# Sliding-window attention steps regrouped by KV head: score matmuls, output split, semaphore counts and host-side head order

A Trainium2 kernel in raw Bass, reviewed for correctness before it was run.

## The reference

~~~python
import jax, jax.numpy as jnp
from jax import lax
import numpy as np
D_MODEL = 1024
BATCH = 1
SEQ = 2048
DEPTH = 1
HEAD_DIM = 64
ATT_Q_HEADS = 6
ATT_KV_HEADS = 2
ATT_GROUP = ATT_Q_HEADS // ATT_KV_HEADS
RET_HEADS = 6
POOL_WIDTH = D_MODEL - (ATT_Q_HEADS + RET_HEADS) * HEAD_DIM
POOL_WINDOWS = (2, 4, 8, 16)
POOL_GROUPS = len(POOL_WINDOWS)
POOL_GROUP_WIDTH = POOL_WIDTH // POOL_GROUPS
WINDOW = 128
BLOCK = 128
RET_CHUNK = 128
N_BUCKETS = 32
MAX_DISTANCE = 128
D_FF = 4 * D_MODEL
RMS_EPS = 1e-6
ROPE_BASE = 10000.0
NEG_INF = -1e30
ATT_Q_W = ATT_Q_HEADS * HEAD_DIM
ATT_KV_W = ATT_KV_HEADS * HEAD_DIM
RET_W = RET_HEADS * HEAD_DIM
IN_SIZES = (ATT_Q_W, ATT_KV_W, ATT_KV_W, RET_W, RET_W, RET_W, RET_W, POOL_WIDTH)
IN_WIDTH = sum(IN_SIZES)
SPLIT_POINTS = tuple(int(v) for v in np.cumsum(IN_SIZES)[:-1])
MIX_WIDTH = ATT_Q_W + RET_W + POOL_WIDTH
kernel_name = "hybrid_swa_retention_pool_block"
def rms_norm(x, g):
    xf = x.astype(jnp.float32)
    y = xf * lax.rsqrt(jnp.mean(xf * xf, axis=-1, keepdims=True) + RMS_EPS)
    return (y * g.astype(jnp.float32)).astype(x.dtype)
def t5_bucket(dist):
    max_exact = N_BUCKETS // 2
    n = np.maximum(dist, 0)
    large = max_exact + (np.log(np.maximum(n, 1) / max_exact)
                         / np.log(MAX_DISTANCE / max_exact)
                         * (N_BUCKETS - max_exact)).astype(np.int64)
    large = np.minimum(large, N_BUCKETS - 1)
    return np.where(n < max_exact, n, large).astype(np.int32)
def sliding_window_attention(q, k, v, sinks, rel_bias):
    B, S = q.shape[0], q.shape[1]
    N = S // BLOCK
    qb = q.reshape(B, N, BLOCK, ATT_KV_HEADS, ATT_GROUP, HEAD_DIM)
    kb = k.reshape(B, N, BLOCK, ATT_KV_HEADS, HEAD_DIM)
    vb = v.reshape(B, N, BLOCK, ATT_KV_HEADS, HEAD_DIM)
    def with_prev(t):
        prev = jnp.pad(t, ((0, 0), (1, 0), (0, 0), (0, 0), (0, 0)))[:, :-1]
        return jnp.concatenate([prev, t], axis=2)
    kk, vv = with_prev(kb), with_prev(vb)
    i = np.arange(BLOCK)[:, None]
    j = np.arange(2 * BLOCK)[None, :]
    dist = BLOCK + i - j
    band = (dist >= 0) & (dist < WINDOW)
    in_cur = j >= BLOCK
    blk = jnp.arange(N)[:, None, None]
    valid = jnp.asarray(band)[None] & ((blk > 0) | jnp.asarray(in_cur)[None])
    bias = rel_bias.astype(jnp.float32)[t5_bucket(dist)]
    bias = jnp.transpose(bias, (2, 0, 1)).reshape(ATT_KV_HEADS, ATT_GROUP, BLOCK, 2 * BLOCK)
    scores = jnp.einsum('bnihgd,bnjhd->bnhgij', qb, kk).astype(jnp.float32)
    scores = scores * (HEAD_DIM ** -0.5) + bias
    scores = jnp.where(valid[None, :, None, None], scores, NEG_INF)
    sink = sinks.astype(jnp.float32).reshape(ATT_KV_HEADS, ATT_GROUP)[None, None, :, :, None]
    m = jnp.maximum(scores.max(axis=-1), sink)
    p = jnp.exp(scores - m[..., None])
    denom = p.sum(axis=-1) + jnp.exp(sink - m)
    o = jnp.einsum('bnhgij,bnjhd->bnihgd', p, vv.astype(jnp.float32))
    o = o / jnp.transpose(denom, (0, 1, 4, 2, 3))[..., None]
    return o.reshape(B, S, ATT_Q_W).astype(q.dtype)
def rotary(x, pos):
    inv = 1.0 / (ROPE_BASE ** jnp.linspace(0.0, 1.0, HEAD_DIM // 2, dtype=jnp.float32))
    ang = pos.astype(jnp.float32)[:, None] * inv[None, :]
    cos = jnp.cos(ang)[None, :, None, :]
    sin = jnp.sin(ang)[None, :, None, :]
    xf = x.astype(jnp.float32).reshape(x.shape[:-1] + (HEAD_DIM // 2, 2))
    x1, x2 = xf[..., 0], xf[..., 1]
    return jnp.stack([x1 * cos - x2 * sin, x1 * sin + x2 * cos], axis=-1).reshape(x.shape)
def retention(q, k, v, g):
    B, S = q.shape[0], q.shape[1]
    C = RET_CHUNK
    N = S // C
    H, d = RET_HEADS, HEAD_DIM
    pos = jnp.arange(S)
    qf = rotary(q, pos)
    kf = rotary(k, pos) * (d ** -0.5)
    vf = v.astype(jnp.float32)
    lg = jnp.log(1.0 - 2.0 ** (-5.0 - jnp.arange(H, dtype=jnp.float32)))
    idx = jnp.arange(C, dtype=jnp.float32)
    diff = idx[:, None] - idx[None, :]
    dmask = jnp.where(diff >= 0, jnp.exp(lg[:, None, None] * jnp.maximum(diff, 0.0)), 0.0)
    qc = qf.reshape(B, N, C, H, d)
    kc = kf.reshape(B, N, C, H, d)
    vc = vf.reshape(B, N, C, H, d)
    inner = jnp.einsum('bnihd,bnjhd->bnhij', qc, kc) * dmask
    inner = jnp.einsum('bnhij,bnjhe->bnihe', inner, vc)
    zeta = jnp.exp(lg[:, None] * (C - 1.0 - idx)[None, :])
    U = jnp.einsum('bnjhd,bnjhe,hj->nbhde', kc, vc, zeta)
    g_chunk = jnp.exp(lg * C)[None, :, None, None]
    def step(R, u):
        return R * g_chunk + u, R
    _, R_prev = lax.scan(step, jnp.zeros((B, H, d, d), jnp.float32), U)
    xi = jnp.exp(lg[None, :] * (idx[:, None] + 1.0))
    cross = jnp.einsum('bnihd,nbhde->bnihe', qc, R_prev) * xi[None, None, :, :, None]
    o = inner + cross
    o = o * lax.rsqrt(jnp.mean(o * o, axis=-1, keepdims=True) + RMS_EPS)
    o = o.reshape(B, S, H, d)
    out = jax.nn.silu(g.astype(jnp.float32)) * o
    return out.reshape(B, S, RET_W).astype(q.dtype)
def pool_mixer(u, pool_w, pool_scale):
    B, S = u.shape[0], u.shape[1]
    uf = u.astype(jnp.float32)
    csp = jnp.pad(jnp.cumsum(uf, axis=1), ((0, 0), (1, 0), (0, 0)))
    t = jnp.arange(S)
    groups = []
    for gi, w in enumerate(POOL_WINDOWS):
        sl = slice(gi * POOL_GROUP_WIDTH, (gi + 1) * POOL_GROUP_WIDTH)
        lo = jnp.maximum(t + 1 - w, 0)
        win_sum = csp[:, 1:, sl] - csp[:, lo, sl]
        cnt = (t + 1 - lo).astype(jnp.float32)[None, :, None]
        groups.append(win_sum / cnt - uf[..., sl])
    pooled = jnp.stack(groups, axis=2)
    mixed = jnp.einsum('bsgc,gcd->bsgd', pooled, pool_w.astype(jnp.float32))
    mixed = mixed.reshape(B, S, POOL_WIDTH) * pool_scale.astype(jnp.float32)
    return mixed.astype(u.dtype)
def mixer_sublayer(x, norm_g, w_in, sinks, rel_bias, pool_w, pool_scale, w_out):
    B, S = x.shape[0], x.shape[1]
    h = rms_norm(x, norm_g)
    z = h @ w_in
    qa, ka, va, qr, kr, vr, gr, up = jnp.split(z, SPLIT_POINTS, axis=-1)
    ya = sliding_window_attention(
        qa.reshape(B, S, ATT_Q_HEADS, HEAD_DIM),
        ka.reshape(B, S, ATT_KV_HEADS, HEAD_DIM),
        va.reshape(B, S, ATT_KV_HEADS, HEAD_DIM), sinks, rel_bias)
    yr = retention(qr.reshape(B, S, RET_HEADS, HEAD_DIM),
                   kr.reshape(B, S, RET_HEADS, HEAD_DIM),
                   vr.reshape(B, S, RET_HEADS, HEAD_DIM),
                   gr.reshape(B, S, RET_HEADS, HEAD_DIM))
    yp = pool_mixer(up, pool_w, pool_scale)
    y = jnp.concatenate([ya, yr, yp], axis=-1)
    return x + y @ w_out
def mlp_sublayer(x, norm_g, w_up, w_down):
    h = rms_norm(x, norm_g)
    return x + jnp.square(jax.nn.relu(h @ w_up)) @ w_down
def setup_inputs(seed: int = 0) -> dict:
    key = jax.random.key(seed)
    ks = jax.random.split(key, 12)
    f32 = jnp.float32
    nrm = lambda k, s: jax.random.normal(k, s, dtype=f32)
    return {
        "x": nrm(ks[0], (BATCH, SEQ, D_MODEL)),
        "attn_norm_g": 1.0 + 0.1 * nrm(ks[1], (DEPTH, D_MODEL)),
        "w_in": nrm(ks[2], (DEPTH, D_MODEL, IN_WIDTH)) * D_MODEL ** -0.5,
        "attn_sinks": 0.5 * nrm(ks[3], (DEPTH, ATT_Q_HEADS)),
        "rel_bias": 0.5 * nrm(ks[4], (N_BUCKETS, ATT_Q_HEADS)),
        "pool_w": nrm(ks[5], (DEPTH, POOL_GROUPS, POOL_GROUP_WIDTH, POOL_GROUP_WIDTH)) * POOL_GROUP_WIDTH ** -0.5,
        "pool_scale": 1.0 + 0.1 * nrm(ks[6], (DEPTH, POOL_WIDTH)),
        "w_out": nrm(ks[7], (DEPTH, MIX_WIDTH, D_MODEL)) * MIX_WIDTH ** -0.5,
        "mlp_norm_g": 1.0 + 0.1 * nrm(ks[8], (DEPTH, D_MODEL)),
        "w_up": nrm(ks[9], (DEPTH, D_MODEL, D_FF)) * D_MODEL ** -0.5,
        "w_down": nrm(ks[10], (DEPTH, D_FF, D_MODEL)) * D_FF ** -0.5,
        "final_norm_g": 1.0 + 0.1 * nrm(ks[11], (D_MODEL,)),
    }
def reference(x, attn_norm_g, w_in, attn_sinks, rel_bias, pool_w, pool_scale, w_out,
              mlp_norm_g, w_up, w_down, final_norm_g):
    for layer in range(DEPTH):
        x = mixer_sublayer(x, attn_norm_g[layer], w_in[layer], attn_sinks[layer], rel_bias,
                           pool_w[layer], pool_scale[layer], w_out[layer])
        x = mlp_sublayer(x, mlp_norm_g[layer], w_up[layer], w_down[layer])
    return rms_norm(x, final_norm_g)
_drawn_inputs = setup_inputs
def setup_inputs(seed=0):
    import zlib
    import numpy as np
    out = dict(_drawn_inputs(seed))
    spreads = {}
    factors = {'attn_sinks': 8.0}
    for name, (base, spread) in spreads.items():
        noise = np.random.default_rng([zlib.crc32(name.encode()), seed]).standard_normal(out[name].shape)
        drawn = base * np.exp(spread * noise) if base else spread * noise
        out[name] = __import__('jax').numpy.asarray(drawn.astype(out[name].dtype))
    for name, factor in factors.items():
        out[name] = (out[name] * factor).astype(out[name].dtype)
    return out
~~~

## The kernel before

This version passed the check below.

Parts that the change does not touch are left out, as marked.

~~~python
from contextlib import ExitStack
import numpy as np
import concourse.bass as bass
from concourse import mybir
P = 128
D = 1024
SEQ = 2048
HEAD = 64
NQH, NKV, NRET = 6, 2, 6
GROUP = NQH // NKV
POOLW = 256
WINDOWS = (2, 4, 8, 16)
FF = 4 * D
EPS = 1e-6
NEG = -1e30
NBUCKET = 32
MAXDIST = 128
SCALE = HEAD ** -0.5
C = D // P
QT = 512
NQ = SEQ // QT
NB = QT // P
HT = 1024
NH = SEQ // HT
HB = HT // P
RING = 6
STAGE = 3
NU = 27
NG = FF // (2 * P)
TABW = 2 * NB * HEAD + 32
PADW = 16
F32 = mybir.dt.float32
F32R = mybir.dt.float32r
ALU = mybir.AluOpType
ACT = mybir.ActivationFunctionType
AX = mybir.AxisListType.X
CST = {}
# ... lines 38 to 41 left out
    _at += _width
CSTW = _at
T_GROUP, T_UP1, T_OA, T_OR, NT = 6, 22, 23, 31, 39
def last_tile_of_unit(u):
    if u < 6:
        return u
    if u < 18:
        return T_GROUP + 4 * ((u - 6) // 3) + 3
    return T_UP1 if u == 18 else (T_OR - 1 if u < 22 else NT - 1)
STEP = (((0, 0), (0, 1), (1, 0)), ((1, 1), (1, 2), (0, 2)))
HEAD_ORDER = [3 * g + c for step in STEP for g, c in step]
SLOT = [3, 4, 5, 0, 1, 2] + 2 * [3, 4, 5, 0, 1, 2] + [4, 5, 3, 0, 1, 2, 4, 5, 0]
M_SLOT = (0, 1, 3, 2)
def slot_owner(u):
    same = [v for v in range(min(u, NU)) if SLOT[v] == SLOT[u % NU]]
    if same:
        return True, same[-1]
    return False, max(v for v in range(NU) if SLOT[v] == SLOT[u])
class Events:
    def __init__(self, sem, per, by=1):
# ... lines 62 to 69 left out
def build(nc, x, wmix, wmlp, cst, tab, onehot, gmix, gmlp, gfin, sinks, rel_bias, pool_w, pool_scale, out):
    x2_dram = nc.dram_tensor("x2_dram", (SEQ, D), F32).ap()
    rows_dram = nc.dram_tensor("bias_rows_dram", (NQH, P * 384), F32).ap()
    with ExitStack() as ctx:
        def sb(name, shape, dt=F32, stack=ctx):
            return stack.enter_context(nc.sbuf_tensor(name, shape, dt))
        def ps(name):
            return ctx.enter_context(nc.psum_tensor(name, [P, 512], F32))
        def sem(name):
            return ctx.enter_context(nc.semaphore(name))
# ... lines 80 to 94 left out
        with ExitStack() as mem:
# ... lines 96 to 114 left out
            R = ms("R", [P, 3 * P])
# ... lines 116 to 119 left out
            pscale = ms("pscale", [P, 2])
            poolw = ms("poolw", [P, 2, P])
            pt = ms("pt", [P, 2, 2 * 3 * P])
            rmax = ms("rmax", [P, 2, 3])
            nmax = ms("nmax", [P, 2, 3])
            sde = ms("sde", [P, 2, 3])
            ses = ms("ses", [P, 2, 3])
            rsum = ms("rsum", [P, 2, 3])
            rinv = ms("rinv", [P, 2, 3])
            qk2 = ms("qk", [P, 2, 6 * P])
            junk = ms("junk", [P, D], mybir.dt.bfloat16)
            ss6 = ms("ss6", [P, 6])
            v6 = ms("v6", [P, 6])
            r6 = ms("r6", [P, 6])
            s6 = ms("s6", [P, 6])
            p16 = ms("p16", [P, PADW])
            sc_flat = sc[:, :, :].rearrange("p a b -> p (a b)")
            pt_flat = pt[:, :, :].rearrange("p a b -> p (a b)")
            qkT = sc_flat[:, 0:768]
# ... lines 139 to 190 left out
        xlo_done = Events(sem("xlo_done"), 8)
        whi_done = Events(sem("whi_done"), NU)
        wlo_done = Events(sem("wlo_done"), NU)
        tile_done = Events(sem("tile_done"), NT)
        z_evac = Events(sem("z_evac"), T_OA)
        x2_evac = Events(sem("x2_evac"), NT - T_OA)
        carried = Events(sem("carried"), 5)
        vtr_done = Events(sem("vtr_done"), 1)
        v_evac = Events(sem("v_evac"), 1)
        s_done = Events(sem("s_done"), 24)
        sc_done = Events(sem("sc_done"), 16)
        max_done = Events(sem("max_done"), 8)
        nmax_done = Events(sem("nmax_done"), 8)
        sde_done = Events(sem("sde_done"), 8)
        exp_done = Events(sem("exp_done"), 32)
        den_done = Events(sem("den_done"), 8)
        rinv_done = Events(sem("rinv_done"), 8)
        pn_done = Events(sem("pn_done"), 24)
        ptr_done = Events(sem("ptr_done"), 8)
        pt_evac = Events(sem("pt_evac"), 16)
        o_done = Events(sem("o_done"), 8)
        yAhi_done = Events(sem("yAhi_done"), 16)
        yAlo_done = Events(sem("yAlo_done"), 16)
        rotA_done = Events(sem("rotA_done"), 4)
        rotB_done = Events(sem("rotB_done"), 8)
        qk_done = Events(sem("qk_done"), 4)
        kz_done = Events(sem("kz_done"), 4)
        qktr_done = Events(sem("qktr_done"), 8)
        qkT_evac = Events(sem("qkT_evac"), 8)
        rs_done = Events(sem("rs_done"), 8)
        pm_done = Events(sem("pm_done"), 8)
        ro_done = Events(sem("ro_done"), 4)
# ... lines 223 to 261 left out
        m_wlo = Events(sem("m_wlo"), 4)
        m_up = Events(sem("m_up"), 4)
        m_relu = Events(sem("m_relu"), 4)
        m_rsq = Events(sem("m_rsq"), 4)
        m_uhi = Events(sem("m_uhi"), 4)
        m_ulo = Events(sem("m_ulo"), 4)
        m_down = Events(sem("m_down"), 16)
        m_acc = Events(sem("m_acc"), 16)
        m_fin = Events(sem("m_fin"), HB)
        def out_parts(i):
            (g, c), _, (g_other, c_other) = STEP[i % 2]
            return (slice(0, 2 * P), HEAD * g, slice(c, c + 2)), (slice(2 * P, 3 * P), HEAD * g_other, slice(c_other, c_other + 1))
        def norm_bank(b, j):
            return ((T0, T1), (S0, S1), (dense[1], dense[2]), (OB, T0))[b][j]
        M_NORM_BANK = ((0, 1), (2, 3), (6, 7), (5, 0), (6, 7), (2, 3), (0, 1), (2, 3))
        def m_norm_bank(b, j):
            return bank[M_NORM_BANK[b][j]]
        def cview(name):
            a, b = CST[name]
            return cst[:, a:b]
        zeta = small[:, 0:6]
# ... lines 283 to 297 left out
        def _(sp):
# ... lines 299 to 306 left out
            sp.wait_ge(s_init, 1)
            sp.dma_start(relb[0:NBUCKET, :], rel_bias).then_inc(s_rel, 16)
            sp.dma_start(mhalf[:, :], cview("mhalf")).then_inc(s_ident, 16)
            sp.dma_start(epsc[:, :], cview("eps")).then_inc(s_ident, 16)
            sp.dma_start(ident[:, :], cview("ident")).then_inc(s_ident, 16)
            sp.dma_start(grow[:, :], gmix.to_broadcast([P, D])).then_inc(s_gain, 16)
            for b in range(1, NB):
# ... lines 314 to 318 left out
            sp.dma_start(small[:, 0:20], cst[:, CST["zeta"][0]:CST["invw"][1]]).then_inc(s_const, 16)
            sp.dma_start(sinkb[:, :], sinks.to_broadcast([P, NQH])).then_inc(s_const, 16)
            sp.dma_start(pscale[:, :], pool_scale).then_inc(s_const, 16)
            sp.wait_ge(s_pm, 1)
            for g in range(4):
                a = HEAD * (g % 2)
                sp.dma_start(poolw[a:a + HEAD, g // 2, a:a + HEAD], pool_w[g]).then_inc(s_const, 16)
            sp.wait_ge(s_brow, NQH)
            sp.dma_start(rows_dram.rearrange("h (p m) -> p h m", m=384), rrow).then_inc(s_rowst, 16)
            sp.wait_ge(s_rowst, 16)
# ... lines 329 to 331 left out
            def mixer_loads(q, last):
                sp.wait_ge(qk_done.sem, qk_done.before(q, 3))
                sp.wait_ge(pool16_done.sem, pool16_done.before(q, 7))
                sp.dma_start(tabs[:, :], tab[bass.ds(q * P, P), :]).then_inc(tab_full.sem, 16)
# ... lines 336 to 413 left out
        def _(pool):
# ... lines 415 to 419 left out
            pool.memset(poolw[:, :, :], 0.0).then_inc(s_pm, 1)
            pool.memset(kT[:, :], 0.0).then_inc(s_pm, 1)
            pool.memset(vtok[:, :, :], 0.0).then_inc(s_pm, 1)
            pool.memset(up[:, :, :], 0.0).then_inc(s_pm, 1)
# ... lines 424 to 427 left out
            def split_lo(q, u):
# ... lines 429 to 432 left out
                pool.tensor_tensor(ring_lo[:, s, :], stage[:, u % STAGE, :], ring_hi[:, s, :].bitcast(F32),
                                   ALU.subtract).then_inc(wlo_done.sem, 1)
            def inv_rms(q, n):
                b = n % NB
                pool.wait_ge(sq_done.sem, sq_done.now(q, n))
                pool.tensor_tensor(var[:, b:b + 1], ssum[:, b:b + 1], epsc[:, 0:1], ALU.add).then_inc(var_done.sem, 1)
                pool.wait_ge(var_done.sem, var_done.now(q, n))
                pool.tensor_tensor(rstd[:, b:b + 1], var[:, b:b + 1], mhalf[:, 0:1], ALU.pow).then_inc(rstd_done.sem, 1)
            def inv_rms2(q, b):
                col = bass.ds(q * NB + b, 1)
                pool.wait_ge(sq2_done.sem, sq2_done.now(q, b))
                pool.tensor_tensor(var2[:, col], ssum2[:, col], epsc[:, 0:1], ALU.add).then_inc(var2_done.sem, 1)
                pool.wait_ge(var2_done.sem, var2_done.now(q, b))
                pool.tensor_tensor(rstd2[:, col], var2[:, col], mhalf[:, 0:1], ALU.pow).then_inc(rstd2_done.sem, 1)
            def rot_b(q, b):
                if b == 0:
                    pool.wait_ge(tab_full.sem, tab_full.now(q, 0))
                    pool.wait_ge(z_evac.sem, z_evac.now(q, T_GROUP + 7))
                if b < 2:
                    pool.wait_ge(kz_done.sem, kz_done.before(q, b + 2))
                    pool.wait_ge(qktr_done.sem, qktr_done.before(q, 2 * b + 5))
                else:
                    pool.wait_ge(kz_done.sem, kz_done.now(q, b - 2))
                    pool.wait_ge(qktr_done.sem, qktr_done.now(q, 2 * b - 3))
                src = zt[:, b, 0:768].rearrange("p (h i two) -> p h i two", h=12, two=2)
                dst = qk2[:, b % 2, :].rearrange("p (h i two) -> p h i two", h=12, two=2)
                sn = sin_of(b).rearrange("p (a i two) -> p a i two", a=1, two=2)
                for e in range(2):
                    pool.tensor_tensor(dst[:, :, :, e], src[:, :, :, 1 - e],
                                       sn[:, :, :, e].to_broadcast([P, 12, 32]), ALU.mult).then_inc(rotB_done.sem, 1)
            def kz_of(q, b):
                pool.wait_ge(qk_done.sem, qk_done.now(q, b))
                pool.tensor_tensor(kz_view(b).rearrange("p (h d) -> p h d", h=6),
                                   qk2[:, b % 2, 384:768].rearrange("p (h d) -> p h d", h=6),
                                   zeta.rearrange("p (h a) -> p h a", a=1).to_broadcast([P, 6, HEAD]),
                                   ALU.mult).then_inc(kz_done.sem, 1)
            def decay_state(q, b):
                pool.wait_ge(ro_done.sem, ro_done.now(q, b))
                pool.tensor_tensor(R[:, :], R[:, :], gch[:, :], ALU.mult).then_inc(rg_done.sem, 1)
            def ret_scale(q, b):
                pool.wait_ge(ss6_done.sem, ss6_done.now(q, b))
                pool.tensor_tensor(v6[:, :], ss6[:, :], xi2, ALU.mult).then_inc(v6_done.sem, 1)
                pool.wait_ge(v6_done.sem, v6_done.now(q, 2 * b))
                pool.tensor_tensor(v6[:, :], v6[:, :], epsc[:, 0:6], ALU.add).then_inc(v6_done.sem, 1)
                pool.wait_ge(v6_done.sem, v6_done.now(q, 2 * b + 1))
                pool.tensor_tensor(r6[:, :], v6[:, :], mhalf[:, 0:6], ALU.pow).then_inc(r6_done.sem, 1)
                pool.wait_ge(r6_done.sem, r6_done.now(q, b))
                pool.tensor_tensor(s6[:, :], r6[:, :], xih, ALU.mult).then_inc(s6_done.sem, 1)
            def windows(q, cc):
                if cc == 0:
                    pool.wait_ge(s_done.sem, s_done.now(q, 23))
                    pool.wait_ge(z_evac.sem, z_evac.now(q, T_UP1))
                else:
                    pool.wait_ge(pooled_done.sem, pooled_done.now(q, 1))
                    pool.wait_ge(pool16_done.sem, pool16_done.now(q, 3))
                src, n0 = up[:, cc, :], 1
                for n, step in enumerate((1, 2) if cc == 0 else (1, 2, 4, 8)):
                    dst = win_a if n % 2 == 0 else win_b
                    lo = 2 * step - 1
                    if n:
                        pool.wait_ge(win_done.sem, win_done.now(q, 2 * cc + n - 1))
                    pool.tensor_tensor(dst[:, lo:PADW + QT], src[:, lo:PADW + QT],
                                       src[:, lo - step:PADW + QT - step], ALU.add).then_inc(win_done.sem, 1)
                    src = dst
            def mixer_pool(q, last):
# ... lines 498 to 563 left out
        def _(act):
# ... lines 565 to 604 left out
            def x_hi(q, b):
                for j in range(2):
# ... lines 607 to 610 left out
                    act.activation(hT_hi[:, 4 * j:4 * j + 4, b * P:(b + 1) * P],
                                   norm_bank(b, j)[:, :].rearrange("p (c t) -> p c t", c=4), ACT.Copy).then_inc(xhi_done.sem, 1)
            def evac_T(q, t):
                act.wait_ge(tile_done.sem, tile_done.now(q, t))
# ... lines 615 to 623 left out
                else:
                    act.wait_ge(carried.sem, carried.now(q, 2))
                    dst = up[:, 0 if t == 5 else 1, PADW:PADW + QT]
                act.activation(dst, src, ACT.Copy).then_inc(z_evac.sem, 1)
            def evac_G(q, t):
                act.wait_ge(tile_done.sem, tile_done.now(q, T_GROUP + t))
                g, b = t // 4, t % 4
                act.activation(zt[:, b, 384 * g:384 * g + 384], dense[(T_GROUP + t) % 3][:, 0:384],
                               ACT.Copy).then_inc(z_evac.sem, 1)
            def exps(q, i):
                b, g = i // 2, i % 2
# ... lines 635 to 641 left out
            def evac_pt(q, i):
# ... lines 643 to 645 left out
                    act.wait_ge(o_done.sem, o_done.now(q, i - 2))
                for half in range(2):
                    act.activation(pt[:, k, 384 * half:384 * half + 384], (T0, T1)[half][:, 0:384],
                                   ACT.Copy).then_inc(pt_evac.sem, 1)
            def yA_high(q, i):
                b, g = i // 2, i % 2
                act.wait_ge(o_done.sem, o_done.now(q, i))
                if i == 0:
                    act.wait_ge(tile_done.sem, tile_done.before(q, T_OR - 1))
                for cols, a, chunks in out_parts(i):
                    act.activation(yA_hi[a:a + HEAD, chunks, b * P:(b + 1) * P],
                                   OB[a:a + HEAD, cols].rearrange("p (c t) -> p c t", t=P), ACT.Copy).then_inc(yAhi_done.sem, 1)
            def evac_qkT(q, b):
                for k in range(2):
                    act.wait_ge(qktr_done.sem, qktr_done.now(q, 2 * b + k))
                    if k == 0:
                        if b == 0:
                            act.wait_ge(ptr_done.sem, ptr_done.now(q, 7))
                        else:
                            act.wait_ge(ro_done.sem, ro_done.now(q, b - 1))
                    act.activation(qkT[:, 384 * k:384 * k + 384], (T0, T1)[k][:, 0:384], ACT.Copy).then_inc(qkT_evac.sem, 1)
            def ret_out(q, b):
                act.wait_ge(ro_done.sem, ro_done.now(q, b))
                act.wait_ge(qktr_done.sem, qktr_done.now(q, 2 * b + 1))
                if b:
                    act.wait_ge(ya_done.sem, ya_done.now(q, b - 1))
                    act.wait_ge(gate_done.sem, gate_done.now(q, b - 1))
                act.activation(osb_view(b), OB[:, 0:384], ACT.Copy).then_inc(osb_done.sem, 1)
                if b == 0:
                    act.wait_ge(o_done.sem, o_done.now(q, 7))
                act.activation(sq, OB[:, 0:384], ACT.Square).then_inc(sqr_done.sem, 1)
                act.activation(th, zt[:, b, 1152:1536], ACT.Tanh, scale=0.5).then_inc(th_done.sem, 1)
            def yR_high(q, b):
                act.wait_ge(ytr_done.sem, ytr_done.now(q, b))
                act.activation(hT_hi[:, 0:3, b * P:(b + 1) * P], T0[:, 0:384].rearrange("p (c t) -> p c t", c=3),
                               ACT.Copy).then_inc(yRhi_done.sem, 1)
            def yP_high(q, cc):
                act.wait_ge(mix_done.sem, mix_done.now(q, cc))
                act.activation(hT_hi[:, 3 + cc, :], T1[:, :], ACT.Copy, scale=pscale[:, cc:cc + 1]).then_inc(yPhi_done.sem, 1)
            def mixer_act(q, last):
                for b in range(NB):
# ... lines 687 to 701 left out
                act.wait_ge(carried.sem, carried.now(q, 1))
                act.activation(vtok[:, 1:NB + 1, :], T0[:, :].rearrange("p (b d) -> p b d", b=NB), ACT.Copy).then_inc(v_evac.sem, 1)
                for i in range(8):
                    evac_G(q, 2 * i)
# ... lines 706 to 778 left out
            def up_high(G, t):
# ... lines 780 to 782 left out
                act.activation(u_hi[:, t % 2, 512 * (t // 2):512 * (t // 2) + 512], rsq[:, t % 2, :],
                               ACT.Copy).then_inc(m_uhi.sem, 1)
            def mlp_group_act(G, first=None, last=None):
                m_split_hi(G, 0)
# ... lines 787 to 813 left out
        def _(dve):
# ... lines 815 to 818 left out
            dve.wait_ge(s_rel, 32)
            dve.tensor_copy(relw, relb.rearrange("p (h a) -> p h a", a=1).to_broadcast([NBUCKET + 1, NQH, P])).then_inc(s_relw, 1)
            def x_norm(q, n):
                b = n % NB
# ... lines 823 to 825 left out
            def x_lo(q, b):
                for j in range(2):
                    dve.wait_ge(xhi_done.sem, xhi_done.now(q, 2 * b + j))
                    cols = slice(b * P, (b + 1) * P)
                    dve.tensor_tensor(hT_lo[:, 4 * j:4 * j + 4, cols], norm_bank(b, j)[:, :].rearrange("p (c t) -> p c t", c=4),
                                      hT_hi[:, 4 * j:4 * j + 4, cols].bitcast(F32), ALU.subtract).then_inc(xlo_done.sem, 1)
            def scores(q, i):
                b, g, k = i // 2, i % 2, i % 2
                src = bias0 if b == 0 else bias
                dve.wait_ge(s_done.sem, s_done.now(q, 3 * i + 2))
                if i == 0:
                    dve.wait_ge(xtr_done.sem, xtr_done.now(q, 7))
                    dve.wait_ge(s_bias, 16 * NQH)
                    dve.tensor_copy(bias0[:, :, P:2 * P], bias[:, :, P:2 * P]).then_inc(carried.sem, 1)
                    dve.wait_ge(carried.sem, carried.now(q, 3))
                elif i >= 2:
                    dve.wait_ge(ptr_done.sem, ptr_done.now(q, i - 2))
                bv = src[:, 3 * g:3 * g + 3, :].rearrange("p h m -> p (h m)")
                dve.scalar_tensor_tensor(out=sc[:, k, 0:512], in0=S0[:, :], scalar=SCALE, in1=bv[:, 0:512],
                                         op0=ALU.mult, op1=ALU.add).then_inc(sc_done.sem, 1)
                dve.scalar_tensor_tensor(out=sc[:, k, 512:768], in0=S1[:, 0:256], scalar=SCALE, in1=bv[:, 512:768],
                                         op0=ALU.mult, op1=ALU.add).then_inc(sc_done.sem, 1)
                dve.wait_ge(sc_done.sem, sc_done.now(q, 2 * i + 1))
                dve.tensor_reduce(rmax[:, k, :], sc[:, k, :].rearrange("p (h m) -> p h m", h=3), AX, ALU.max).then_inc(max_done.sem, 1)
# ... lines 850 to 852 left out
                dve.wait_ge(nmax_done.sem, nmax_done.now(q, i))
                dve.tensor_tensor(sde[:, k, :], nmax[:, k, :], sinkb[:, 3 * g:3 * g + 3], ALU.add).then_inc(sde_done.sem, 1)
            def softmax(q, i):
                k = i % 2
                dve.wait_ge(exp_done.sem, exp_done.now(q, 4 * i + 3))
                dve.tensor_tensor(rsum[:, k, :], rsum[:, k, :], ses[:, k, :], ALU.add).then_inc(den_done.sem, 1)
                dve.wait_ge(den_done.sem, den_done.now(q, i))
                dve.reciprocal(rinv[:, k, :], rsum[:, k, :]).then_inc(rinv_done.sem, 1)
                dve.wait_ge(rinv_done.sem, rinv_done.now(q, i))
                for h in range(3):
                    v = sc[:, k, 256 * h:256 * h + 256]
                    dve.tensor_scalar(v, v, rinv[:, k, h:h + 1], None, ALU.mult).then_inc(pn_done.sem, 1)
            def yA_low(q, i):
                b = i // 2
                for k, (cols, a, chunks) in enumerate(out_parts(i)):
                    dve.wait_ge(yAhi_done.sem, yAhi_done.now(q, 2 * i + k))
                    dve.tensor_tensor(yA_lo[a:a + HEAD, chunks, b * P:(b + 1) * P],
                                      OB[a:a + HEAD, cols].rearrange("p (c t) -> p c t", t=P),
                                      yA_hi[a:a + HEAD, chunks, b * P:(b + 1) * P].bitcast(F32), ALU.subtract).then_inc(yAlo_done.sem, 1)
            def rot_a(q, b):
                dve.wait_ge(rotB_done.sem, rotB_done.now(q, 2 * b + 1))
                v = zt[:, b, 0:768].rearrange("p (h d) -> p h d", h=12)
                dve.tensor_tensor(v, v, cos_of(b).rearrange("p (a d) -> p a d", a=1).to_broadcast([P, 12, HEAD]),
                                  ALU.mult).then_inc(rotA_done.sem, 1)
            def rot_add(q, b):
                dve.wait_ge(rotA_done.sem, rotA_done.now(q, b))
                dve.tensor_tensor(qk2[:, b % 2, :], qk2[:, b % 2, :], zt[:, b, 0:768], ALU.add).then_inc(qk_done.sem, 1)
            def decay_scores(q, b):
                for k in range(2):
                    dve.wait_ge(rs_done.sem, rs_done.now(q, 2 * b + k))
                    if b and k == 0:
                        dve.wait_ge(ro_done.sem, ro_done.now(q, b - 1))
                    dve.tensor_tensor(Pm[:, 384 * k:384 * k + 384], (S0, S1)[k][:, 0:384],
                                      cmask[:, 384 * k:384 * k + 384], ALU.mult).then_inc(pm_done.sem, 1)
            def state(q, b):
                dve.wait_ge(ru_done.sem, ru_done.now(q, b))
                dve.wait_ge(rg_done.sem, rg_done.now(q, b))
                for k in range(2):
                    a = HEAD * k
                    rv = R[a:a + HEAD, :].rearrange("p (c two d) -> p c two d", c=3, two=2)[:, :, k, :]
                    uv = S0[a:a + HEAD, 0:384].rearrange("p (c two d) -> p c two d", c=3, two=2)[:, :, k, :]
                    dve.tensor_tensor(rv, uv, rv, ALU.add).then_inc(R_done.sem, 1)
            def ret_sums(q, b):
                dve.wait_ge(sqr_done.sem, sqr_done.now(q, b))
                dve.tensor_reduce(ss6[:, :], sq.rearrange("p (h d) -> p h d", h=6), AX, ALU.add).then_inc(ss6_done.sem, 1)
            def ret_y(q, b):
                dve.wait_ge(th_done.sem, th_done.now(q, b))
                if b:
                    dve.wait_ge(y_done.sem, y_done.now(q, b - 1))
                dve.scalar_tensor_tensor(out=gate, in0=th, scalar=1.0, in1=zt[:, b, 1152:1536],
                                         op0=ALU.add, op1=ALU.mult).then_inc(gate_done.sem, 1)
                dve.wait_ge(s6_done.sem, s6_done.now(q, b))
                dve.wait_ge(osb_done.sem, osb_done.now(q, b))
# ... lines 906 to 913 left out
            def yR_low(q, b):
                dve.wait_ge(yRhi_done.sem, yRhi_done.now(q, b))
                dve.tensor_tensor(hT_lo[:, 0:3, b * P:(b + 1) * P], T0[:, 0:384].rearrange("p (c t) -> p c t", c=3),
                                  hT_hi[:, 0:3, b * P:(b + 1) * P].bitcast(F32), ALU.subtract).then_inc(yRlo_done.sem, 1)
            def pool_first(q, cc):
                if cc == 0:
# ... lines 920 to 923 left out
                for k in range(2):
# ... lines 925 to 930 left out
                    dve.tensor_tensor(pooled[a:a + HEAD, 0:PADW], p16[a:a + HEAD, :], up[a:a + HEAD, cc, PADW:2 * PADW],
                                       ALU.subtract).then_inc(pool16_done.sem, 1)
            def pool_rest(q, cc):
                if cc == 0:
# ... lines 935 to 1121 left out
        def _(pe):
# ... lines 1123 to 1145 left out
            def norm_transposes(q, b):
                pe.wait_ge(xn_done.sem, xn_done.now(q, b))
                for j in range(2):
# ... lines 1149 to 1165 left out
                    last.then_inc(xtr_done.sem, 1)
            def proj_part(t, cols):
                s = SLOT[t if t < 6 else 18]
                wh = ring_hi[:, s, :].rearrange("p (c n) -> p c n", c=C)
# ... lines 1170 to 1172 left out
            def proj_T(q, t):
                pe.wait_ge(wlo_done.sem, wlo_done.now(q, t if t < 6 else 18))
                free_bank(q, t)
                proj_part(t, slice(0, QT)).then_inc(tile_done.sem, 1)
            def proj_first(q, half):
                if half == 0:
# ... lines 1179 to 1190 left out
                wh = ring_hi[:, s:s + 3, :].rearrange("p s (c n) -> p c s n", c=C)
                wl = ring_lo[:, s:s + 3, :].rearrange("p s (c n) -> p c s n", c=C)
                tok = slice(b * P, (b + 1) * P)
                three(dense[(T_GROUP + t) % 3][:, 0:384].rearrange("p (s n) -> p s n", s=3),
                      [(hT_hi[:, c, tok], hT_lo[:, c, tok], wh[:, c], wl[:, c]) for c in range(C)]).then_inc(tile_done.sem, 1)
            def out_tile(q, n):
                b, half = (n % 8) // 2, n % 2
                tok, cols = slice(b * P, (b + 1) * P), slice(512 * half, 512 * half + 512)
                if n < 8:
                    pe.wait_ge(yAlo_done.sem, yAlo_done.now(q, 4 * b + 3))
                    srcs = [(yA_hi[:, m, tok], yA_lo[:, m, tok], 19 + m) for m in range(3)]
                else:
                    pe.wait_ge(yRlo_done.sem, yRlo_done.now(q, b))
                    srcs = [(hT_hi[:, m, tok], hT_lo[:, m, tok], 22 + m) for m in range(5)]
                free_bank(q, T_OA + n)
                dst = dense[(T_OA + n) % 3][:, :]
                pairs = [(ah, al, ring_hi[:, SLOT[u], cols], ring_lo[:, SLOT[u], cols]) for ah, al, u in srcs]
                if n == 0:
                    pe.wait_ge(wlo_done.sem, wlo_done.now(q, 21))
# ... lines 1210 to 1212 left out
                else:
                    three(dst, pairs).then_inc(tile_done.sem, 1)
            def out_tile_8_rest(q):
                dst = dense[(T_OA + 8) % 3][:, :]
                pairs = [(hT_hi[:, m, 0:P], hT_lo[:, m, 0:P], ring_hi[:, SLOT[22 + m], 0:512], ring_lo[:, SLOT[22 + m], 0:512])
                         for m in (3, 4)]
                pe.wait_ge(wlo_done.sem, wlo_done.now(q, 25))
                pe.wait_ge(yPlo_done.sem, yPlo_done.now(q, 1))
                three(dst, pairs[0:1], first=False, final=False)
                pe.wait_ge(wlo_done.sem, wlo_done.now(q, 26))
                three(dst, pairs[1:2], first=False).then_inc(tile_done.sem, 1)
            def att_scores(q, i):
                b = i // 2
                if i == 0:
                    pe.wait_ge(z_evac.sem, z_evac.now(q, 3))
                    pe.wait_ge(xlo_done.sem, xlo_done.now(q, 7))
                else:
                    pe.wait_ge(sc_done.sem, sc_done.now(q, 2 * i - 1))
                for h in (0, 2, 1):
                    g, c = STEP[i % 2][h]
                    a = HEAD * g
                    dst = S0[:, 256 * h:256 * h + 256] if h < 2 else S1[:, 0:256]
                    pe.matmul(dst, qT[a:a + HEAD, c, b * P:(b + 1) * P], kT[a:a + HEAD, b * P:(b + 2) * P],
                              start=True, stop=True).then_inc(s_done.sem, 1)
            def att_transposes(q, i):
                k = i % 2
                pe.wait_ge(pn_done.sem, pn_done.now(q, 3 * i + 2))
                if i == 0:
                    pe.wait_ge(v_evac.sem, v_evac.now(q, 0))
                    pe.wait_ge(xlo_done.sem, xlo_done.now(q, 7))
                else:
                    pe.wait_ge(pt_evac.sem, pt_evac.now(q, 2 * i - 1))
                for half in range(2):
                    for h in range(3):
                        last = pe.transpose((T0, T1)[half][:, h * P:(h + 1) * P],
                                            sc[:, k, 256 * h + P * half:256 * h + P * half + P], ident[:, :])
                last.then_inc(ptr_done.sem, 1)
            def att_out(q, i):
                b, k = i // 2, i % 2
                pe.wait_ge(pt_evac.sem, pt_evac.now(q, 2 * i + 1))
                if i:
                    pe.wait_ge(yAlo_done.sem, yAlo_done.now(q, 2 * i - 1))
                else:
                    pe.wait_ge(sqr_done.sem, sqr_done.before(q, 3))
                    pe.wait_ge(osb_done.sem, osb_done.before(q, 3))
                    pe.wait_ge(v_evac.sem, v_evac.now(q, 0))
                for half in range(2):
                    last = pe.matmul(OB[:, 0:384], vtok[:, b + half, :], pt[:, k, 384 * half:384 * half + 384],
                                     start=(half == 0), stop=(half == 1))
                last.then_inc(o_done.sem, 1)
            def qk_transposes(q, b):
                pe.wait_ge(qk_done.sem, qk_done.now(q, b))
                if b == 0:
                    pe.wait_ge(pt_evac.sem, pt_evac.now(q, 15))
                elif b == 1:
                    pe.wait_ge(qkT_evac.sem, qkT_evac.now(q, 1))
                else:
                    pe.wait_ge(yRlo_done.sem, yRlo_done.now(q, b - 2))
                    pe.wait_ge(yPlo_done.sem, yPlo_done.now(q, b - 2))
                for k in range(2):
                    for c in range(3):
                        last = pe.transpose((T0, T1)[k][:, c * P:(c + 1) * P], qk2[:, b % 2, 384 * k + c * P:384 * k + (c + 1) * P], ident[:, :])
                    last.then_inc(qktr_done.sem, 1)
            def ret_scores(q, b):
                pe.wait_ge(qkT_evac.sem, qkT_evac.now(q, 2 * b + 1))
                if b:
                    pe.wait_ge(R_done.sem, R_done.now(q, 2 * b - 1))
                    pe.wait_ge(pm_done.sem, pm_done.now(q, 2 * b - 1))
                else:
                    pe.wait_ge(sc_done.sem, sc_done.now(q, 15))
                for h in range(6):
# ... lines 1284 to 1287 left out
                    if c == 2:
                        last.then_inc(rs_done.sem, 1)
            def ret_outs(q, b):
                pe.wait_ge(pm_done.sem, pm_done.now(q, 2 * b + 1))
                if b:
                    pe.wait_ge(R_done.sem, R_done.now(q, 2 * b - 1))
                    pe.wait_ge(sqr_done.sem, sqr_done.now(q, b - 1))
                else:
                    pe.wait_ge(R_done.sem, R_done.before(q, 7))
                    pe.wait_ge(yAlo_done.sem, yAlo_done.now(q, 15))
                for c in range(3):
                    for h in (2 * c, 2 * c + 1):
                        pe.matmul(OB[:, h * HEAD:(h + 1) * HEAD], Pm[:, (3 * (h % 2) + c) * P:(3 * (h % 2) + c + 1) * P],
                                         zt[:, b, 768 + h * HEAD:768 + (h + 1) * HEAD], start=(h % 2 == 0), stop=False,
                                  skip_group_check=True)
                    last = pe.matmul(OB[:, c * P:(c + 1) * P], qkT[:, c * P:(c + 1) * P], R[:, c * P:(c + 1) * P],
                                     start=False, stop=True, skip_group_check=True)
                last.then_inc(ro_done.sem, 1)
                pe.wait_ge(kz_done.sem, kz_done.now(q, b))
# ... lines 1307 to 1318 left out
            def pool_mix(q, cc):
                pe.wait_ge(pooled_done.sem, pooled_done.now(q, 2 * cc + 1))
                pe.wait_ge(pool16_done.sem, pool16_done.now(q, 4 * cc + 3))
                pe.wait_ge(qkT_evac.sem, qkT_evac.now(q, 3 + 2 * cc))
                pe.matmul(T1[:, :], poolw[:, cc, :], pooled[:, :], start=True, stop=True).then_inc(mix_done.sem, 1)
            def mixer_pe(q):
                norm_transposes(q, 0)
# ... lines 1326 to 1508 left out
def kernel(x, attn_norm_g, w_in, attn_sinks, rel_bias, pool_w, pool_scale, w_out, mlp_norm_g, w_up, w_down, final_norm_g):
    import concourse.bacc as bacc
    from concourse.bass_utils import run_bass_kernel_spmd
    def a(v):
        return np.asarray(v)
    cst, tab, onehot = shape_constants()
    arrays = {
        "x": a(x).reshape(SEQ, D),
        "wmix": layout_mixer_weights(a(w_in)[0], a(w_out)[0]),
        "wmlp": layout_mlp_weights(a(w_up)[0], a(w_down)[0]),
        "cst": cst, "tab": tab, "onehot": onehot,
        "gmix": a(attn_norm_g).reshape(1, D), "gmlp": a(mlp_norm_g).reshape(1, D),
        "gfin": a(final_norm_g).reshape(1, D), "sinks": a(attn_sinks)[:, HEAD_ORDER].reshape(1, NQH), "rel_bias": a(rel_bias)[:, HEAD_ORDER],
        "pool_w": a(pool_w)[0], "pool_scale": a(pool_scale).reshape(2, P).T,
    }
    arrays = {f"in_{k}": np.ascontiguousarray(v) for k, v in arrays.items()}
    nc = bacc.Bacc("TRN2", target_bir_lowering=False, num_devices=1)
    args = [nc.dram_tensor(k, v.shape, mybir.dt.from_np(v.dtype), kind="ExternalInput").ap() for k, v in arrays.items()]
    out = nc.dram_tensor("out", (SEQ, D), F32, kind="ExternalOutput").ap()
    build(nc, *args, out)
    got = run_bass_kernel_spmd(nc, [arrays], core_ids=[0])
    return got.results[0]["out"].reshape(1, SEQ, D)
~~~

## The change

The mixer's attention handles three query heads per step. This version gives each step the three heads that share one KV head, so step parity selects the KV head and the partition half `a = HEAD * g` directly. The step table and host-side permutation of sinks and relative bias go away, and each step's output is split by one ScalarE copy and one VectorE subtract instead of two of each. The score, `yAhi` and `yAlo` semaphores drop to one increment per step, and a few unused constants and one tensor name are tidied.

~~~diff
--- before.py
+++ after.py
@@ -5,11 +5,10 @@
 P = 128
 D = 1024
 SEQ = 2048
 HEAD = 64
-NQH, NKV, NRET = 6, 2, 6
-GROUP = NQH // NKV
-POOLW = 256
+NQH, NRET = 6, 6
+GROUP = 3
 WINDOWS = (2, 4, 8, 16)
 FF = 4 * D
 EPS = 1e-6
 NEG = -1e30
@@ -47,10 +46,8 @@
         return u
     if u < 18:
         return T_GROUP + 4 * ((u - 6) // 3) + 3
     return T_UP1 if u == 18 else (T_OR - 1 if u < 22 else NT - 1)
-STEP = (((0, 0), (0, 1), (1, 0)), ((1, 1), (1, 2), (0, 2)))
-HEAD_ORDER = [3 * g + c for step in STEP for g, c in step]
 SLOT = [3, 4, 5, 0, 1, 2] + 2 * [3, 4, 5, 0, 1, 2] + [4, 5, 3, 0, 1, 2, 4, 5, 0]
 M_SLOT = (0, 1, 3, 2)
 def slot_owner(u):
     same = [v for v in range(min(u, NU)) if SLOT[v] == SLOT[u % NU]]
@@ -125,9 +122,9 @@
             sde = ms("sde", [P, 2, 3])
             ses = ms("ses", [P, 2, 3])
             rsum = ms("rsum", [P, 2, 3])
             rinv = ms("rinv", [P, 2, 3])
-            qk2 = ms("qk", [P, 2, 6 * P])
+            qk = ms("qk", [P, 2, 6 * P])
             junk = ms("junk", [P, D], mybir.dt.bfloat16)
             ss6 = ms("ss6", [P, 6])
             v6 = ms("v6", [P, 6])
             r6 = ms("r6", [P, 6])
@@ -196,9 +193,9 @@
         x2_evac = Events(sem("x2_evac"), NT - T_OA)
         carried = Events(sem("carried"), 5)
         vtr_done = Events(sem("vtr_done"), 1)
         v_evac = Events(sem("v_evac"), 1)
-        s_done = Events(sem("s_done"), 24)
+        s_done = Events(sem("s_done"), 8)
         sc_done = Events(sem("sc_done"), 16)
         max_done = Events(sem("max_done"), 8)
         nmax_done = Events(sem("nmax_done"), 8)
         sde_done = Events(sem("sde_done"), 8)
@@ -208,10 +205,10 @@
         pn_done = Events(sem("pn_done"), 24)
         ptr_done = Events(sem("ptr_done"), 8)
         pt_evac = Events(sem("pt_evac"), 16)
         o_done = Events(sem("o_done"), 8)
-        yAhi_done = Events(sem("yAhi_done"), 16)
-        yAlo_done = Events(sem("yAlo_done"), 16)
+        yAhi_done = Events(sem("yAhi_done"), 8)
+        yAlo_done = Events(sem("yAlo_done"), 8)
         rotA_done = Events(sem("rotA_done"), 4)
         rotB_done = Events(sem("rotB_done"), 8)
         qk_done = Events(sem("qk_done"), 4)
         kz_done = Events(sem("kz_done"), 4)
@@ -267,11 +264,8 @@
         m_ulo = Events(sem("m_ulo"), 4)
         m_down = Events(sem("m_down"), 16)
         m_acc = Events(sem("m_acc"), 16)
         m_fin = Events(sem("m_fin"), HB)
-        def out_parts(i):
-            (g, c), _, (g_other, c_other) = STEP[i % 2]
-            return (slice(0, 2 * P), HEAD * g, slice(c, c + 2)), (slice(2 * P, 3 * P), HEAD * g_other, slice(c_other, c_other + 1))
         def norm_bank(b, j):
             return ((T0, T1), (S0, S1), (dense[1], dense[2]), (OB, T0))[b][j]
         M_NORM_BANK = ((0, 1), (2, 3), (6, 7), (5, 0), (6, 7), (2, 3), (0, 1), (2, 3))
         def m_norm_bank(b, j):
@@ -454,17 +448,17 @@
                 else:
                     pool.wait_ge(kz_done.sem, kz_done.now(q, b - 2))
                     pool.wait_ge(qktr_done.sem, qktr_done.now(q, 2 * b - 3))
                 src = zt[:, b, 0:768].rearrange("p (h i two) -> p h i two", h=12, two=2)
-                dst = qk2[:, b % 2, :].rearrange("p (h i two) -> p h i two", h=12, two=2)
+                dst = qk[:, b % 2, :].rearrange("p (h i two) -> p h i two", h=12, two=2)
                 sn = sin_of(b).rearrange("p (a i two) -> p a i two", a=1, two=2)
                 for e in range(2):
                     pool.tensor_tensor(dst[:, :, :, e], src[:, :, :, 1 - e],
                                        sn[:, :, :, e].to_broadcast([P, 12, 32]), ALU.mult).then_inc(rotB_done.sem, 1)
             def kz_of(q, b):
                 pool.wait_ge(qk_done.sem, qk_done.now(q, b))
                 pool.tensor_tensor(kz_view(b).rearrange("p (h d) -> p h d", h=6),
-                                   qk2[:, b % 2, 384:768].rearrange("p (h d) -> p h d", h=6),
+                                   qk[:, b % 2, 384:768].rearrange("p (h d) -> p h d", h=6),
                                    zeta.rearrange("p (h a) -> p h a", a=1).to_broadcast([P, 6, HEAD]),
                                    ALU.mult).then_inc(kz_done.sem, 1)
             def decay_state(q, b):
                 pool.wait_ge(ro_done.sem, ro_done.now(q, b))
@@ -479,9 +473,9 @@
                 pool.wait_ge(r6_done.sem, r6_done.now(q, b))
                 pool.tensor_tensor(s6[:, :], r6[:, :], xih, ALU.mult).then_inc(s6_done.sem, 1)
             def windows(q, cc):
                 if cc == 0:
-                    pool.wait_ge(s_done.sem, s_done.now(q, 23))
+                    pool.wait_ge(s_done.sem, s_done.now(q, 7))
                     pool.wait_ge(z_evac.sem, z_evac.now(q, T_UP1))
                 else:
                     pool.wait_ge(pooled_done.sem, pooled_done.now(q, 1))
                     pool.wait_ge(pool16_done.sem, pool16_done.now(q, 3))
@@ -651,11 +645,11 @@
                 b, g = i // 2, i % 2
                 act.wait_ge(o_done.sem, o_done.now(q, i))
                 if i == 0:
                     act.wait_ge(tile_done.sem, tile_done.before(q, T_OR - 1))
-                for cols, a, chunks in out_parts(i):
-                    act.activation(yA_hi[a:a + HEAD, chunks, b * P:(b + 1) * P],
-                                   OB[a:a + HEAD, cols].rearrange("p (c t) -> p c t", t=P), ACT.Copy).then_inc(yAhi_done.sem, 1)
+                a = HEAD * g
+                act.activation(yA_hi[a:a + HEAD, :, b * P:(b + 1) * P],
+                               OB[a:a + HEAD, 0:384].rearrange("p (c t) -> p c t", c=3), ACT.Copy).then_inc(yAhi_done.sem, 1)
             def evac_qkT(q, b):
                 for k in range(2):
                     act.wait_ge(qktr_done.sem, qktr_done.now(q, 2 * b + k))
                     if k == 0:
@@ -831,9 +825,9 @@
                                       hT_hi[:, 4 * j:4 * j + 4, cols].bitcast(F32), ALU.subtract).then_inc(xlo_done.sem, 1)
             def scores(q, i):
                 b, g, k = i // 2, i % 2, i % 2
                 src = bias0 if b == 0 else bias
-                dve.wait_ge(s_done.sem, s_done.now(q, 3 * i + 2))
+                dve.wait_ge(s_done.sem, s_done.now(q, i))
                 if i == 0:
                     dve.wait_ge(xtr_done.sem, xtr_done.now(q, 7))
                     dve.wait_ge(s_bias, 16 * NQH)
                     dve.tensor_copy(bias0[:, :, P:2 * P], bias[:, :, P:2 * P]).then_inc(carried.sem, 1)
@@ -862,22 +856,21 @@
                 for h in range(3):
                     v = sc[:, k, 256 * h:256 * h + 256]
                     dve.tensor_scalar(v, v, rinv[:, k, h:h + 1], None, ALU.mult).then_inc(pn_done.sem, 1)
             def yA_low(q, i):
-                b = i // 2
-                for k, (cols, a, chunks) in enumerate(out_parts(i)):
-                    dve.wait_ge(yAhi_done.sem, yAhi_done.now(q, 2 * i + k))
-                    dve.tensor_tensor(yA_lo[a:a + HEAD, chunks, b * P:(b + 1) * P],
-                                      OB[a:a + HEAD, cols].rearrange("p (c t) -> p c t", t=P),
-                                      yA_hi[a:a + HEAD, chunks, b * P:(b + 1) * P].bitcast(F32), ALU.subtract).then_inc(yAlo_done.sem, 1)
+                b, a = i // 2, HEAD * (i % 2)
+                dve.wait_ge(yAhi_done.sem, yAhi_done.now(q, i))
+                dve.tensor_tensor(yA_lo[a:a + HEAD, :, b * P:(b + 1) * P],
+                                  OB[a:a + HEAD, 0:384].rearrange("p (c t) -> p c t", c=3),
+                                  yA_hi[a:a + HEAD, :, b * P:(b + 1) * P].bitcast(F32), ALU.subtract).then_inc(yAlo_done.sem, 1)
             def rot_a(q, b):
                 dve.wait_ge(rotB_done.sem, rotB_done.now(q, 2 * b + 1))
                 v = zt[:, b, 0:768].rearrange("p (h d) -> p h d", h=12)
                 dve.tensor_tensor(v, v, cos_of(b).rearrange("p (a d) -> p a d", a=1).to_broadcast([P, 12, HEAD]),
                                   ALU.mult).then_inc(rotA_done.sem, 1)
             def rot_add(q, b):
                 dve.wait_ge(rotA_done.sem, rotA_done.now(q, b))
-                dve.tensor_tensor(qk2[:, b % 2, :], qk2[:, b % 2, :], zt[:, b, 0:768], ALU.add).then_inc(qk_done.sem, 1)
+                dve.tensor_tensor(qk[:, b % 2, :], qk[:, b % 2, :], zt[:, b, 0:768], ALU.add).then_inc(qk_done.sem, 1)
             def decay_scores(q, b):
                 for k in range(2):
                     dve.wait_ge(rs_done.sem, rs_done.now(q, 2 * b + k))
                     if b and k == 0:
@@ -1196,9 +1189,9 @@
             def out_tile(q, n):
                 b, half = (n % 8) // 2, n % 2
                 tok, cols = slice(b * P, (b + 1) * P), slice(512 * half, 512 * half + 512)
                 if n < 8:
-                    pe.wait_ge(yAlo_done.sem, yAlo_done.now(q, 4 * b + 3))
+                    pe.wait_ge(yAlo_done.sem, yAlo_done.now(q, 2 * b + 1))
                     srcs = [(yA_hi[:, m, tok], yA_lo[:, m, tok], 19 + m) for m in range(3)]
                 else:
                     pe.wait_ge(yRlo_done.sem, yRlo_done.now(q, b))
                     srcs = [(hT_hi[:, m, tok], hT_lo[:, m, tok], 22 + m) for m in range(5)]
@@ -1221,20 +1214,20 @@
                 three(dst, pairs[0:1], first=False, final=False)
                 pe.wait_ge(wlo_done.sem, wlo_done.now(q, 26))
                 three(dst, pairs[1:2], first=False).then_inc(tile_done.sem, 1)
             def att_scores(q, i):
-                b = i // 2
+                b, g = i // 2, i % 2
+                a = HEAD * g
                 if i == 0:
                     pe.wait_ge(z_evac.sem, z_evac.now(q, 3))
                     pe.wait_ge(xlo_done.sem, xlo_done.now(q, 7))
                 else:
                     pe.wait_ge(sc_done.sem, sc_done.now(q, 2 * i - 1))
-                for h in (0, 2, 1):
-                    g, c = STEP[i % 2][h]
-                    a = HEAD * g
+                for h in range(3):
                     dst = S0[:, 256 * h:256 * h + 256] if h < 2 else S1[:, 0:256]
-                    pe.matmul(dst, qT[a:a + HEAD, c, b * P:(b + 1) * P], kT[a:a + HEAD, b * P:(b + 2) * P],
-                              start=True, stop=True).then_inc(s_done.sem, 1)
+                    last = pe.matmul(dst, qT[a:a + HEAD, h, b * P:(b + 1) * P], kT[a:a + HEAD, b * P:(b + 2) * P],
+                                     start=True, stop=True)
+                last.then_inc(s_done.sem, 1)
             def att_transposes(q, i):
                 k = i % 2
                 pe.wait_ge(pn_done.sem, pn_done.now(q, 3 * i + 2))
                 if i == 0:
@@ -1250,9 +1243,9 @@
             def att_out(q, i):
                 b, k = i // 2, i % 2
                 pe.wait_ge(pt_evac.sem, pt_evac.now(q, 2 * i + 1))
                 if i:
-                    pe.wait_ge(yAlo_done.sem, yAlo_done.now(q, 2 * i - 1))
+                    pe.wait_ge(yAlo_done.sem, yAlo_done.now(q, i - 1))
                 else:
                     pe.wait_ge(sqr_done.sem, sqr_done.before(q, 3))
                     pe.wait_ge(osb_done.sem, osb_done.before(q, 3))
                     pe.wait_ge(v_evac.sem, v_evac.now(q, 0))
@@ -1270,9 +1263,9 @@
                     pe.wait_ge(yRlo_done.sem, yRlo_done.now(q, b - 2))
                     pe.wait_ge(yPlo_done.sem, yPlo_done.now(q, b - 2))
                 for k in range(2):
                     for c in range(3):
-                        last = pe.transpose((T0, T1)[k][:, c * P:(c + 1) * P], qk2[:, b % 2, 384 * k + c * P:384 * k + (c + 1) * P], ident[:, :])
+                        last = pe.transpose((T0, T1)[k][:, c * P:(c + 1) * P], qk[:, b % 2, 384 * k + c * P:384 * k + (c + 1) * P], ident[:, :])
                     last.then_inc(qktr_done.sem, 1)
             def ret_scores(q, b):
                 pe.wait_ge(qkT_evac.sem, qkT_evac.now(q, 2 * b + 1))
                 if b:
@@ -1293,9 +1286,9 @@
                     pe.wait_ge(R_done.sem, R_done.now(q, 2 * b - 1))
                     pe.wait_ge(sqr_done.sem, sqr_done.now(q, b - 1))
                 else:
                     pe.wait_ge(R_done.sem, R_done.before(q, 7))
-                    pe.wait_ge(yAlo_done.sem, yAlo_done.now(q, 15))
+                    pe.wait_ge(yAlo_done.sem, yAlo_done.now(q, 7))
                 for c in range(3):
                     for h in (2 * c, 2 * c + 1):
                         pe.matmul(OB[:, h * HEAD:(h + 1) * HEAD], Pm[:, (3 * (h % 2) + c) * P:(3 * (h % 2) + c + 1) * P],
                                          zt[:, b, 768 + h * HEAD:768 + (h + 1) * HEAD], start=(h % 2 == 0), stop=False,
@@ -1517,9 +1510,9 @@
         "wmix": layout_mixer_weights(a(w_in)[0], a(w_out)[0]),
         "wmlp": layout_mlp_weights(a(w_up)[0], a(w_down)[0]),
         "cst": cst, "tab": tab, "onehot": onehot,
         "gmix": a(attn_norm_g).reshape(1, D), "gmlp": a(mlp_norm_g).reshape(1, D),
-        "gfin": a(final_norm_g).reshape(1, D), "sinks": a(attn_sinks)[:, HEAD_ORDER].reshape(1, NQH), "rel_bias": a(rel_bias)[:, HEAD_ORDER],
+        "gfin": a(final_norm_g).reshape(1, D), "sinks": a(attn_sinks).reshape(1, NQH), "rel_bias": a(rel_bias),
         "pool_w": a(pool_w)[0], "pool_scale": a(pool_scale).reshape(2, P).T,
     }
     arrays = {f"in_{k}": np.ascontiguousarray(v) for k, v in arrays.items()}
     nc = bacc.Bacc("TRN2", target_bir_lowering=False, num_devices=1)
~~~

## The check

The check is the build for the chip, then a run in the instruction-level simulator with its race detector on. The run must end, and the outputs must be finite and agree with the reference within bounds. The ways it can end:

A. it passes
B. a data race: two accesses to the same memory (SBUF, PSUM or DRAM) that nothing orders, a PSUM bank conflict among them
C. a semaphore race: a wait that different increments can meet, or an increment or clear that is not ordered with a wait and can change what the wait sees
D. deadlock or hang: instructions wait on each other for ever, whether the build finds the cycle, the simulator stops, or the run times out
E. NaN or inf turns up in an output or on the way
F. wrong values: finite, but they differ from the reference by more than the check allows
G. a read of memory that was never written or still holds another tile's data, or an access out of bounds
H. the build refuses the kernel: no space, an operand or instruction that the hardware rules do not allow, or a check of the builder such as low-precision accumulation
I. the chip stops the program with an error

## The review, before the run

**Head mapping (the main value risk).** The old table placed head `3*g+c` at `qT[HEAD*g:, c]` and at `yA[HEAD*g:, c]`. For example, head 3 was `(1, 0)`, at partition 64 and chunk 0. The new code reads `qT[a:a + HEAD, h, ...]` with `a = HEAD * g`, so step i holds heads 3g, 3g+1 and 3g+2, all against `kT[a:a + HEAD]`. That is the reference's grouping.

The bias slice `3 * g:3 * g + 3` and `sinkb[:, 3 * g:3 * g + 3]` are unchanged. Both arrays now arrive in natural order, because `HEAD_ORDER` was dropped for both together. The weight layouts are untouched, and the old placement shows that they match.

**Output.** `att_out` multiplies by all 128 columns of `vtok`, so OB rows `a:a+64` hold KV head g and columns `h*128` hold head h. One `[64, 3, 128]` view copies to chunks 0..2 at the same partitions. Over steps 2b and 2b+1, both halves of all three chunks are written. The `:` slice needs `yA_hi` to have exactly three chunks, which `for m in range(3)` in `out_tile` supports.

**s_done: 24 to 8.** There is one increment on the last matmul of each step, over 8 steps. PE matmuls finish in order, per the Trainium skill's "TensorE: Matmul & The Clock Gate", so the last one covers S0 and S1. All three now share one row group as well. `scores` waits for `now(q, i)`, and `windows` waits for `now(q, 7)`, the eighth. Both match.

**yAhi/yAlo: 16 to 8.** There is one increment each per step.
- `yA_low` waits for yAhi i.
- `att_out` waits for yAlo i-1.
- `out_tile` waits for 2b+1, which is both steps of block b.
- `ret_outs` waits for 7.

No visible wait keeps an old index such as 15 or 4b+3.

**PSUM S0/S1.** Steps alternate row groups into the same banks. `sc_done.now(q, 2 * i - 1)` holds step i until both VectorE reads of step i-1 are done, so two row tiles never write one bank together. Two `start=True` matmuls share S0, but each is complete alone and they use disjoint columns. A cleared written-bit does not erase data, and the old order did the same.

**PSUM OB.** ScalarE reads it after `o_done`. VectorE reads it after `yAhi_done`, and PE rewrites it after `yAlo_done`. The overlap between the two old parts is gone, so ordering is stricter than before.

**Reuse across quarters.** `yA_hi` at i=0 still waits for `tile_done.before(q, T_OR - 1)`, and `yA_lo` follows through `yAhi_done`. The `qT` overwrite is behind `tile_done`, which PE raises after its earlier reads of `qT`.

**First step.** Step 0 now reads q chunk 2, which the old code first read in step 1. `z_evac.now(q, 3)` covers four evacuations, three q chunks and k by the projection order. The old step 1 added no further `z_evac` wait, so the i=0 wait already had to cover chunk 2. `s_bias, 16 * NQH` covers the bias of all heads.

**Operands.** Start partitions are 0 or 64, and equal for `qT` and `kT`. `yA_low` has one PSUM and one SBUF input, both starting at a. Numerics are the same operations on regrouped heads.

**Deadlock.** Each wait names the same event as before in new units, so no new edge closes a cycle.

**Least trusted place.** Lines left out could still mention `STEP`, `HEAD_ORDER`, `NKV`, `POOLW` or `qk2`, or wait on an old index of the three resized semaphores. The first would break the build and the second would hang. The visible uses were all converted consistently, including the distant ones in `windows` and `ret_outs`.

Chances: A 91%, B 2%, C 1%, D 2%, E 0.5%, F 2%, G 0.5%, H 1%, I 0%.

Forecast: A

## The result

The version passed the check.

## Why

The version before the change passed the check, so its layout and ordering are a tested base. What has to hold is that each converted place says the same thing in new units.

**Head placement.** The old table paired `(g, c)` with `HEAD_ORDER = [3 * g + c ...]`, and read `qT[a:a + HEAD, c, ...]` with `a = HEAD * g`. Head 3g+c was therefore already at partition half g, chunk c, both in `qT` and in `yA_hi`. The new step g reads chunks 0, 1, 2 of half g, which are heads 3g to 3g+2. Slot h of step g takes the bias and sink at index 3g+h, so natural order is now right.

The old `HEAD_ORDER` works out to [0, 1, 3, 4, 5, 2]. Had it stayed on either array, step 0's third head would have taken head 3's bias or sink, and all three heads of step 1 would have been wrong. That gives wrong values with no ordering fault (not run).

**Score completion.** `last.then_inc(s_done.sem, 1)` sits on the third matmul of a step, the one into S1. PE matmuls finish in order, so it also covers the two in S0. `scores` waits for `now(q, i)` and `windows` for `now(q, 7)`, the last of eight. An increment on the first matmul would have let VectorE read S0 and S1 too early. A leftover `now(q, 23)` would have asked for an event past the quarter's eight (neither run).

**Score banks.** Consecutive steps write S0 and S1 from different row groups. `sc_done.now(q, 2 * i - 1)` makes step i wait for both reads of step i-1, and those reads wait for that step's last matmul. The two steps cannot write one bank together.

**Output bank.** ScalarE reads OB after `o_done`, VectorE after `yAhi_done.now(q, i)`, and PE rewrites it in `att_out` after `yAlo_done.now(q, i - 1)`. Each link now carries one increment per step.

The riskiest slip is in that last wait. In code order, PE's `att_out` for i = 1 has its `yAlo_done` wait first and its matmuls, ending in `o_done`, after it. With the old `2 * i - 1` that wait would ask for the second yAlo event. `yA_low` for step 1 raises that event, and it waits for `yA_high` for step 1, which waits for the `o_done` behind PE's own wait. PE would stand still (not run).

**Consumers of yA.** `out_tile` waits for `2 * b + 1`, the second step of block b, after which both halves of all three chunks are written. The old `4 * b + 3` would reach index 11 at b = 2, past the eight events of a quarter. `ret_outs` waits for 7, the last step, before PE reuses OB.

**Query chunks.** Step 0 now reads chunk 2, which step 1 read first before. Steps after the first have no `z_evac` wait in `att_scores`, which suggests that `z_evac.now(q, 3)` already covered all three chunks, though a wait in the omitted PE code between steps could have done it. The pass, with the race detector on, shows that step 0's read of chunk 2 is ordered.

**Not settled.** The pass shows that nothing in the omitted lines still breaks on a removed name or a resized semaphore, but those lines are not there to read, and neither is the body of `Events`. What the single half of the PE rows per step does to speed is not shown.

## On a chip

The simulator pass leaves timing open: no run above times the new grouping, which puts a step's three score matmuls in one half of the PE rows where both halves were used before. On PSUM, the Trainium skill's page "PSUM — Partial Sum Buffer" says two engines in one bank and quadrant at once raise an error on the chip; by the code, the S0, S1 and OB accesses that this change touches are ordered by semaphores, so no new exposure is visible. A run on a chip is not shown.

## The review in hindsight

The forecast of A was right. The deciding step was to recover the physical layout from the old table, with head 3 at `(1, 0)`, and to see that the new indices address the same places while bias and sinks lose their permutation together. The second was the walk over every visible wait on the three resized semaphores, including the distant ones in `windows` and `ret_outs`.

The point about chunk 2 was right, but its argument was not complete: the old step 1 had no further `z_evac` wait in `att_scores`, yet the omitted PE code between the steps could have held one.

One small flaw is in the deadlock paragraph, "Each wait names the same event as before in new units, so no new edge closes a cycle." It is not exact. The first part of `yA_low` used to wait only for the first ScalarE copy of the step, and now waits for one copy of all three heads. The conclusion stands, because that copy's own wait is on `o_done`, as it was for the two old copies, plus the `tile_done` wait at i = 0 that was there before. The forecast did not depend on the wording.

## What to carry to other kernels

When several increments per step are merged into one, list every wait on that semaphore in every engine's program and convert its index. An index left in old units can ask for an event that lies behind the waiter itself or in a later trip. Put the single increment on the last instruction of an engine that finishes in order, as PE does for matmuls. When a permutation is removed, check that every array which carried it drops it together, and use the passing version's indices to learn where the data really lies.
